# A change to a kernel

A Trainium2 kernel in raw Bass. Each change is traced through the code before it is run; then its result is given, and at the end why.

## The inputs

From the reference program:

~~~python
D_MODEL = 2048
BATCH = 1
SEQ = 256
DEPTH = 1
CTX_LEN = 256
GRID_W = 64
GLA_HEADS = 4
GLA_V_WIDTH = D_MODEL // 2
GLA_K_WIDTH = GLA_V_WIDTH // 2
GLA_HEAD_K = GLA_K_WIDTH // GLA_HEADS
GLA_HEAD_V = GLA_V_WIDTH // GLA_HEADS
GLA_GATE_RANK = 16
GLA_GATE_TEMP = 16.0
GLA_CHUNK = 64
HY_WIDTH = D_MODEL // 2
HY_EMB_DIM = 33
HY_FILTER_HIDDEN = 64
HY_N_INNER = 2
HY_FAST_DECAY = 0.3
HY_SLOW_DECAY = 1.5
HY_DECAY_TARGET = 1e-2
FFN_HIDDEN = ((8 * D_MODEL // 3 + 255) // 256) * 256
NORM_EPS = 1e-6
IN_SIZES = (GLA_K_WIDTH, GLA_K_WIDTH, GLA_V_WIDTH, GLA_GATE_RANK, GLA_GATE_RANK,
            GLA_V_WIDTH, 3 * HY_WIDTH, 2 * D_MODEL)
IN_WIDTH = sum(IN_SIZES)
IN_OFFSETS = tuple(sum(IN_SIZES[:i + 1]) for i in range(len(IN_SIZES) - 1))
CTX_COL_START = IN_SIZES[0]
CTX_COL_END = sum(IN_SIZES[:5])
kernel_name = "hybrid_gla_hyena_dit_layer"
~~~

The reference program's inputs, by name, type and shape:

~~~text
x: float32 [1, 256, 2048]
c: float32 [1, 2048]
ctx: float32 [1, 256, 2048]
c_ctx: float32 [2048]
w_ada: float32 [1, 2048, 12288]
b_ada: float32 [1, 12288]
norm_pre_mix: float32 [1, 2048]
norm_post_mix: float32 [1, 2048]
norm_pre_ffn: float32 [1, 2048]
norm_post_ffn: float32 [1, 2048]
w_in: float32 [1, 2048, 10272]
gla_wg_f: float32 [1, 16, 512]
gla_bg_f: float32 [1, 512]
gla_wg_b: float32 [1, 16, 512]
gla_bg_b: float32 [1, 512]
gla_norm: float32 [1, 256]
hy_short_w: float32 [1, 3, 3072]
hy_short_b: float32 [1, 3072]
hy_emb_w: float32 [1, 33, 64]
hy_emb_b: float32 [1, 64]
hy_mlp_w: float32 [1, 2, 64, 64]
hy_mlp_b: float32 [1, 2, 64]
hy_freq: float32 [1, 3, 64]
hy_out_w: float32 [1, 64, 2048]
hy_skip: float32 [1, 1024]
p_gla: float32 [1, 1024, 2048]
p_hy: float32 [1, 1024, 2048]
w_out: float32 [1, 2048, 2048]
ffn_gate: float32 [1, 2048, 5632]
ffn_up: float32 [1, 2048, 5632]
ffn_down: float32 [1, 5632, 2048]
~~~

## The kernel

This version passes the check below. Parts that the changes do not touch are left out, as marked.

~~~python
import math
from contextlib import ExitStack
import numpy as np
import concourse.bass as bass
from concourse import mybir
D, SEQ, CTX = 2048, 256, 256
HEADS, DK, DV, RANK = 4, 128, 256, 16
KW_, VW_ = HEADS * DK, HEADS * DV
CHUNK, TEMP = 64, 16.0
HY, EMB, HID = 1024, 33, 64
FFN = 5632
EPS = 1e-6
P = 128
KD = D // P
C_Q, C_K, C_V, C_LR = 0, KW_, 2 * KW_, 2 * KW_ + VW_
C_G = C_LR + 2 * RANK
C_ZH = C_G + VW_
C_MG = C_ZH + 3 * HY
K_ID, K_ONE, K_TRI, K_TRC, K_REL, K_FWD = 0, 128, 256, 640, 896, 1408
K_SEL = K_FWD + 1024
K_END = K_SEL + 32
def layer(nc, x, c, ctxt, c_ctx, w_ada, b_ada, n_pre_mix, n_post_mix, n_pre_ffn, n_post_ffn, w_in,
# ... lines 23 to 27 left out
    MUL, ADD, SUB = ALU.mult, ALU.add, ALU.subtract
    es = ExitStack()
    with es:
        def sem(name):
            return es.enter_context(nc.semaphore(name))
        KB = 1024
        O_RAW, O_HI, O_A2, O_ACC, O_GB = 0, 32 * KB, 48 * KB, 56 * KB, 64 * KB
        O_HX, O_RC, O_M, O_C = 72 * KB, 104 * KB, 136 * KB, 192 * KB
        O_COL = O_C + K_END * 4
        O_EVC = O_COL + 1728
# ... lines 38 to 40 left out
        es.enter_context(nc.sbuf_tensor("arena", [P, ARENA], u8))
        BASE = nc.sbuf_base - ARENA
        def at(name, off, shape, dt=f32):
            return nc.alloc_sbuf_tensor_at(name, shape, dt, offset=BASE + off)
# ... lines 45 to 50 left out
        grow = at("grow", O_GB, [P, D])
        hxc = at("hxc", O_HX, [P, 2, KD, 512], f32r)
        hx, hc = hxc[:, 0], hxc[:, 1]
        ada_raw = [at(f"ada_raw{i}", O_M + o * KB, [P, 4, 512]) for i, o in enumerate((0, 8, 48))]
# ... lines 55 to 58 left out
        filt_f = at("filt_f", O_RC + 8 * KB, [P, HY])
        filt_b = at("filt_b", O_RC + 12 * KB, [P, HY])
        kk = at("kk", O_RC + 16 * KB, [P, 2, 2, HY])
        toks = at("toks", O_M + 16 * KB, [P, 4, D])
        outw = at("outw", O_RC + 24 * KB, [HID, D])
# ... lines 64 to 69 left out
        junk = at("junk", O_GB, [P, D])
# ... lines 71 to 74 left out
        mlpw = at("mlpw", O_RAW + 25 * KB + 256, [HID, 2, HID])
        vrow1 = at("vrow1", O_RAW + 28 * KB, [P, P])
        vrow2 = at("vrow2", O_RAW + 28 * KB + 512, [112, P])
        wgz = at("wgz", O_GB + 4 * KB, [33, 1024])
        kk2 = at("kk2", O_M, [P, 2, 2, HY])
        kl = at("kl", O_M + 16 * KB, [P, 2, KW_])
        vl = at("vl", O_M + 20 * KB, [P, 2, VW_])
        kc = at("kc", O_M + 28 * KB, [P, 2, KW_])
        lr = at("lr", O_M + 32 * KB, [33, 512])
        qt = at("qt", O_M + 36 * KB, [P, HEADS, SEQ])
# ... lines 85 to 96 stand in the diff
        qq = at("qq", O_M + 4 * KB, [P, 2, 2, 2, P])
        sn = at("sn", O_M + 8 * KB, [P, 2, 3, DV])
# ... lines 99 to 105 stand in the diff
        ut = at("ut", O_RC + 16 * KB, [P, 2, HY])
        yhy = at("yhy", O_M + 40 * KB, [P, 8, SEQ])
        inv = at("inv", O_M + 16 * KB, [P, 4, SEQ])
        tf = at("tf", O_GB, [P, 4, 512])
        mg = at("mg", O_RC, [P, 32, SEQ])
        ohl = at("ohl", O_M, [P, 8, 512], f32r)
        yhl = at("yhl", O_M + 20 * KB, [P, 8, 512], f32r)
        mer = at("mer", O_HX, [P, KD, 512], f32r)
        evh = at("evh", O_M + 36 * KB, [P, 2, SEQ])
        pa = at("pa", O_M + 38 * KB, [P, 2, SEQ])
        pb = at("pb", O_M + 40 * KB, [P, 2, SEQ])
        evc = at("evc", O_EVC, [P, 2, SEQ])
        x1 = at("x1", O_RC, [P, 2, D])
        xn = at("xn", O_M, [P, 2, D])
        yt = at("yt", O_M + 16 * KB, [P, 2, D])
        evt2 = at("evt2", O_M + 36 * KB, [P, 4, SEQ])
        hx2 = at("hx2", O_HX, [P, KD, 512], f32r)
        hf = at("hf", O_M, [P, FFN // P, SEQ])
        ft = at("ft", O_M + 44 * KB, [P, 4, 512])
        hs = at("hs", O_RC + 16 * KB, [P, 4, 512], f32r)
        yo = at("yo", O_HX, [P, 2, D])
        junk2 = at("junk2", O_M, [P, 2, D])
        cp = at("cp", O_C, [P, K_END])
        col1 = at("col1", O_COL, [P, P])
        col2 = at("col2", O_COL + 512, [P, 112])
        modc = at("modc", O_COL + 960, [P, 6, KD])
# ... lines 132 to 134 left out
        st = at("st", O_COL + 1472, [P, 40])
        eps = at("eps", O_COL + 1632, [P, 1])
        ident = cp[:, K_ID:K_ID + P]
        ones = cp[:, K_ONE:K_ONE + P]
# ... lines 139 to 145 left out
        G_NORM, SH_W, SH_B, SKIP, L_B, L_F = 0, 2, 74, 98, 106, 109
        ps = es.enter_context(nc.psum_tensor("ps", [P, 4096], f32))
        def bank(b, n=1):
            return ps[:, 512 * b:512 * (b + n)]
        def halves(b, part):
            return bank(b, 2).rearrange("p (t h n) -> p t h n", t=2, h=2)[:, :, part, :]
# ... lines 152 to 167 left out
        t_sem = {e: sem(f"start_{e}") for e in "pda"}
# ... lines 169 to 172 left out
        x_sem = {e: sem(f"step_{e}") for e in "pda"}
# ... lines 174 to 183 left out
        g_silu = sem("g_silu")
# ... lines 185 to 190 left out
        c_act, c_dve, c_pe = sem("c_act"), sem("c_dve"), sem("c_pe")
# ... lines 192 to 215 left out
                return kvw_in[u % 5], 16 * (u // 5 + 1)
            return w_in_s[u % RING], 16 * ((u - NKV) // RING + 1)
        def banks_of(n):
            kind, i, _ = GROUPS[n]
            if kind in ("p", "w"):
                return 4 * (i % 2)
            return 4 + 2 * (n % 2)
        STEPS = [("lrsum", 0, 25, "apd"), ("decay", 1, 27, "pad"), ("ctxw", 0, 32, "pad"),
                 ("ctxs", 0, 35, "pa"), ("decay", 0, 37, "pad"), ("kstate", 0, 42, "pad"),
                 ("kturn", 0, 44, "pad")]
# ... lines 226 to 238 stand in the diff
            return [n for n, s in enumerate(STEPS) if s[2] == u]
        def upto(table, engine, n):
            return sum(engine in s[-1] for s in table[:n + 1])
        def enter_step(eng, me, table, sems, n):
            order = table[n][-1]
            k = order.index(me)
            for e in (order[:k] if k else "pda"):
                v = upto(table, e, n if k else n - 1)
                if v and (k or e != me):
# ... lines 248 to 256 left out
        START = [("turn", 0, "pda"), ("turn", 1, "pd")]
        START += [("sine", i, "pda") for i in range(3)]
# ... lines 259 to 281 left out
        def unit_source(u):
# ... lines 283 to 286 left out
            if kind in ("q", "g", "zh", "mg"):
                c0 = {"q": C_Q, "g": C_G, "zh": C_ZH, "mg": C_MG}[kind] + 256 * i
                return w3[:, 4 * q:4 * q + 4, c0:c0 + 256], 4
# ... lines 290 to 294 left out
        def _(sp):
# ... lines 296 to 298 left out
            for c0, c1 in ((K_ID, K_ONE + P), (K_SEL, K_END)):
                sp.dma_start(cp[:, c0:c1], k_pack[:, c0:c1]).then_inc(s_id, 16)
# ... lines 301 to 370 left out
        def _(pool):
# ... lines 372 to 376 left out
            def a2_load(a):
# ... lines 378 to 380 left out
                if a < 32:
                    c0, k, dst = 3 * D + 1024 * (a // 16), a % 16, a2k[:, a % 2, :]
                else:
                    c0, k, dst = D * A2_CHUNK[a // 32] + 1024 * (r % 2), r // 2, a2raw[:, a % 2, :]
                pool.dma_start(dst, ada[:, k, c0:c0 + 1024]).then_inc(a2_in[a % 2], 16)
            pool.wait_ge(t_sem["a"], upto(START, "a", startno("sine", 2)))
# ... lines 387 to 397 left out
            for a in range(10, 32):
                a2_load(a)
            pool.wait_ge(kv_pe, 12 * (NB - 1) + 1)
            pool.dma_start(cp[:, K_TRI:K_FWD], k_pack[:, K_TRI:K_FWD]).then_inc(s_tri, 16)
            pool.wait_ge(s_zero, 4)
            for dst, srcw in ((wgz[0:RANK, 0:KW_], wg_f), (wgz[RANK:2 * RANK, KW_:2 * KW_], wg_b),
                              (wgz[32:33, 0:KW_], bg_f), (wgz[32:33, KW_:2 * KW_], bg_b)):
                pool.dma_start(dst, srcw).then_inc(s_wgz, 16)
            pool.wait_ge(kv_ev, 12 * (NB - 1))
# ... lines 407 to 413 stand in the diff
            for a in range(51, 61):
                a2_load(a)
            pool.wait_ge(x_sem["d"], upto(STEPS, "d", stepno("dft", 3)))
            pool.dma_start(grow[:], b_ada[:, 2 * D:3 * D].broadcast_to([P, D])).then_inc(s_row[0], 16)
            for a in range(61, 64):
                a2_load(a)
            pool.wait_ge(x_sem["p"], upto(STEPS, "p", stepno("red")))
            pool.dma_start(acc[:], n_post_mix.broadcast_to([P, D])).then_inc(s_row[1], 16)
            for a in range(64, 84):
# ... lines 423 to 434 left out
        def _(act):
            mine = [0]
            def link(ins):
                mine[0] += 1
                ins.then_inc(c_act, 1)
                act.wait_ge(c_act, mine[0])
            act.wait_ge(s_zero, 1)
            for v, r0, nr in ((gla_norm, G_NORM, 2), (sh_w, SH_W, 72), (sh_b, SH_B, 24),
# ... lines 443 to 450 left out
            def start_step(name, i=0):
                enter_step(act, "a", START, t_sem, startno(name, i))
                done = t_sem["a"]
                if name == "turn":
# ... lines 455 to 459 left out
            def square(t):
# ... lines 461 to 464 left out
                link(nc.scalar.activation((junk if t < 2 else junkc)[:], toks[:, t, :], ACT.Square,
                                          accum_out=st[:, t:t + 1]))
            def rms(s_):
                nc.scalar.activation(st[:, 4 + 2 * s_:6 + 2 * s_], st[:, 2 * s_:2 * s_ + 2], ACT.Sqrt,
                                     bias=eps[:, 0:1], scale=1.0 / D).then_inc(s_rms, 1)
            def ready(func):
                nc.scalar.activation(st[:, 39:40], eps[:, 0:1], func)
            def kv_copy(idx):
                g_, s_, t = piece(0, idx)
                act.wait_ge(kv_pe, idx + 1)
                nc.scalar.activation(kvp[:, 11 - (4 * g_ + 2 * s_ + t), :], bank(idx % 4), ACT.Copy
                                     ).then_inc(kv_ev0, 1)
            def cut_high(uu):
# ... lines 478 to 480 left out
                nc.scalar.activation(hi[:, uu % 4, :], raw[:, slot_of(uu), :], ACT.Copy
                                     ).then_inc(hi_done, 1)
            def rows(b):
# ... lines 484 to 486 left out
                nc.scalar.activation(modrow[:], bank(6), ACT.Copy).then_inc(ada_rows, 1)
            def affine(k, s_, dst):
                return nc.scalar.activation(
                    dst.rearrange("p (t n) -> p t n", t=2) if dst.ndim == 2 else dst,
                    bank(4 + k % 2)[:, 256 * s_:256 * (s_ + 1)].rearrange("p (t n) -> p t n", t=2),
                    ACT.Identity, bias=modc[:, 2 + s_, k:k + 1], scale=modc[:, s_, k:k + 1])
            def first_modulate(k, s_):
                act.wait_ge(turned, 2 * s_ + k + 1)
                act.wait_ge(ada_mod, 1)
                affine(k, s_, toks[:, 2 * s_:2 * s_ + 2, P * k:P * (k + 1)]).then_inc(evt_done, 1)
            def modulate(k):
# ... lines 498 to 503 left out
                for s_ in range(2):
                    affine(k, s_, toks[:, 2 * s_:2 * s_ + 2, P * k:P * (k + 1)])
                    ins = affine(k, s_, hxc[:, s_, k, 0:256])
                ins.then_inc(evt_done, 1)
            def spectrum(m):
                act.wait_ge(spec_pe, m + 1)
                i, k, half = m // 4, m // 2 % 2, m % 2
                nc.scalar.activation(kk[:, i, k, 512 * half:512 * (half + 1)], bank(7), ACT.Copy
# ... lines 512 to 521 left out
            rows(0)
# ... lines 523 to 544 left out
            rows(1)
# ... lines 546 to 551 left out
            for b in range(1, NB):
# ... lines 553 to 562 left out
                if b < NB - 1:
                    rows(b + 1)
# ... lines 565 to 572 left out
            def evac(n):
# ... lines 574 to 576 left out
                if kind == "w":
                    for t in (1, 0):
                        if t == 0:
                            act.wait_ge(j_dve, 2 * i + 1)
                        nc.scalar.activation(xn[:, t, 1024 * i:1024 * (i + 1)],
                                             bank(b + 2 * t, 2), ACT.Square,
                                             accum_out=st[:, 12 + 2 * i + t:13 + 2 * i + t]
                                             ).then_inc(w_sq if t else ev_act, 1)
                else:
                    if n:
                        act.wait_ge(ev_dve, n)
                    if kind == "p":
                        nc.scalar.activation(evh[:], halves(b + 2, 1), ACT.Copy)
                    nc.scalar.activation(evc[:], halves(b, 1), ACT.Copy).then_inc(ev_act, 1)
# ... lines 591 to 595 left out
            def step(n):
                name, i, _, order = STEPS[n]
                enter_step(act, "a", STEPS, x_sem, n)
                done = x_sem["a"]
                flat_a = t_a[:].rearrange("p a n -> p (a n)")
                if name == "lrsum":
                    act.wait_ge(kv_pe, 12 * (NB - 1) + 1)
                    nc.scalar.activation(lrq[:], bank(7), ACT.Copy).then_inc(done, 1)
                elif name == "decay":
                    link(nc.scalar.activation(flat_a, bank(0, 4), ACT.Abs))
                    link(nc.scalar.activation(flat_a, flat_a, ACT.Exp, scale=-1.0))
                    nc.scalar.activation(flat_a, flat_a, ACT.Ln, bias=1.0).then_inc(done, 1)
                elif name in ("ctxw", "kstate"):
                    nc.scalar.activation(flat_a, bank(0, 4), ACT.Exp).then_inc(done, 1)
                elif name == "ctxs":
                    nc.scalar.activation(s0[:].rearrange("p a n -> p (a n)"), bank(0, 4), ACT.Copy
                                         ).then_inc(done, 1)
                elif name == "kturn":
                    nc.scalar.activation(kt[:].rearrange("p a n -> p (a n)"), bank(0, 2), ACT.Copy
                                         ).then_inc(done, 1)
                elif name == "cum":
                    nc.scalar.activation(ex[:].rearrange("p a b c n -> p (a b c n)"), bank(0, 2),
                                         ACT.Exp)
                    r = bank(0, 2).rearrange("p (a c n) -> p a c n", c=2, n=P)[:, :, 0, :]
# ... lines 620 to 632 stand in the diff
            for uu in range(NKV + 3, NM):
                cut_high(uu)
                done = uu - LAG
                if UNITS[done][4]:
# ... lines 637 to 646 stand in the diff
                        step(n)
            def w_square(t, half, accum):
                return nc.scalar.activation(xn[:, t, 1024 * half:1024 * (half + 1)],
                                            bank(4 * half + 2 * t, 2), ACT.Square,
                                            accum_out=st[:, accum:accum + 1])
            def x_square(t, c0, c1, accum):
                return nc.scalar.activation(xn[:, t, c0:c1], x1[:, t, c0:c1], ACT.Square,
                                            accum_out=st[:, accum:accum + 1])
            def root(dst, src, part):
                return nc.scalar.activation(st[:, dst:dst + 1], st[:, src:src + 1], ACT.Sqrt,
                                            bias=part, scale=1.0 / D)
            nc.scalar.activation(st[:, 38:39], eps[:, 0:1], ACT.Sqrt)
            cut_high(NM)
            act.wait_ge(j_dve, 3)
            link(w_square(0, 1, 14))
# ... lines 662 to 668 left out
            link(x_square(0, 0, D, 22))
            root(24, 22, eps[:, 0:1]).then_inc(j_act, 1)
# ... lines 671 to 673 left out
            link(x_square(1, 1024, D, 36))
            act.wait_ge(j_sum, 2)
            root(25, 36, st[:, 37:38]).then_inc(j_act, 1)
            for j in range(KD):
# ... lines 678 to 682 left out
                nc.scalar.activation(evt2[:, j % 4, :], bank(4 + j % 4)[:, 0:256], ACT.Identity,
                                     bias=modc[:, 5, j:j + 1], scale=modc[:, 4, j:j + 1]
# ... lines 685 to 687 left out
            def high_at(base_u, j, slot, it=None, per=16):
# ... lines 689 to 693 left out
                nc.scalar.activation(hi[:, slot, :], raw[:, uu % RING, :], ACT.Copy
                                     ).then_inc(hi_done, 1)
            def gate_up(it, j):
                high_at(NM, j, j % 4, it)
                if j in (10, 18):
# ... lines 699 to 701 left out
                    nc.scalar.activation(ft[:, 0].rearrange("p (t n) -> p t n", t=2),
                                         halves(4 * k, 1), ACT.Copy)
                    nc.scalar.activation(ft[:, 1].rearrange("p (t n) -> p t n", t=2),
                                         halves(4 * k + 2, 1), ACT.Copy).then_inc(f_act, 1)
# ... lines 706 to 712 left out
            def hidden_high(kt_i, slot, it=None):
# ... lines 714 to 720 left out
                nc.scalar.activation(hs[:, slot, 0:256], src, ACT.Copy).then_inc(hs_hi, 1)
# ... lines 722 to 734 left out
            nc.scalar.activation(st[:, 19:20], eps[:, 0:1], ACT.Sqrt)
            for t, half, finished in ((0, 1, 1), (0, 0, 1), (1, 0, 2), (1, 1, 3)):
                act.wait_ge(y_done, finished)
                if (t, half) == (0, 0):
                    act.wait_ge(y_row, 1)
                nc.scalar.activation(junk2[:, t, 1024 * half:1024 * (half + 1)],
                                     bank(4 * t + 2 * half, 2), ACT.Square,
                                     accum_out=st[:, 28 + 2 * t + half:29 + 2 * t + half]
                                     ).then_inc(y_sq, 1)
                if half != t:
                    continue
                act.wait_ge(y_sum, t + 1)
                nc.scalar.activation(st[:, 34 + t:35 + t], st[:, 32 + t:33 + t], ACT.Sqrt,
                                     bias=eps[:, 0:1], scale=1.0 / D).then_inc(e_act, 1)
        @block.vector
        def _(dve):
            mine = [0]
            V = nc.vector
            def link(ins):
                mine[0] += 1
                ins.then_inc(c_dve, 1)
                dve.wait_ge(c_dve, mine[0])
            V.memset(vrow2[:], 0.0).then_inc(s_zero, 1)
            V.memset(eps[:], EPS).then_inc(s_zero, 1)
            V.memset(csp[:], 0.0).then_inc(s_zero, 1)
            def start_step(name, i=0):
                enter_step(dve, "d", START, t_sem, startno(name, i))
                done = t_sem["d"]
                if name == "turn":
# ... lines 764 to 772 left out
                    else:
                        V.tensor_copy(col2[:], bank(5)[:, 0:112]).then_inc(done, 1)
# ... lines 775 to 805 left out
            def a2(a):
# ... lines 807 to 812 left out
                else:
# ... lines 814 to 817 left out
                    elif r < 2 and a < 96:
                        dve.wait_ge(x_sem["d"], upto(STEPS, "d", stepno("row")))
# ... lines 820 to 832 left out
            def inverse(s_):
                dve.wait_ge(s_rms, s_ + 1)
# ... lines 835 to 848 left out
            def first_features(k, s_):
                dve.wait_ge(evt_done, 2 * s_ + k + 1)
# ... lines 851 to 861 left out
            def kv_evac(b, idx):
                p = 12 * b + idx
                g_, s_, t = piece(b, idx)
                part = kvp[:, 11 - idx, :]
# ... lines 866 to 874 left out
                V.tensor_tensor(dst, bank(idx % 4), part, ADD).then_inc(kv_ev, 1)
# ... lines 876 to 930 left out
            def evac(n):
# ... lines 932 to 934 left out
                if kind == "q":
                    link(V.tensor_tensor(qt[:, 2 * i:2 * i + 2], halves(b, 0), evc[:], ADD))
                    V.tensor_scalar(qt[:, 2 * i:2 * i + 2], qt[:, 2 * i:2 * i + 2], DK ** -0.5,
                                    None, MUL).then_inc(ev_dve, 1)
                elif kind in ("g", "mg"):
                    if kind == "g":
                        dve.wait_ge(x_sem["p"], upto(STEPS, "p", stepno("ctxs")))
                    dst = (g if kind == "g" else mg)[:, 2 * i:2 * i + 2]
                    V.tensor_tensor(dst, halves(b, 0), evc[:], ADD).then_inc(ev_dve, 1)
                elif kind == "zh":
                    link(V.tensor_tensor(evc[:], halves(b, 0), evc[:], ADD))
                    part, tile0 = i // 4, 2 * (i % 4)
                    dst = (x0[:, tile0:tile0 + 2], u_[:, tile0:tile0 + 2], zc[:])[part]
                    taps = lambda k, j: col2[:, SH_W + 24 * k + j:SH_W + 24 * k + j + 1]
                    for t in range(2):
                        j = 2 * i + t
                        ins = V.tensor_scalar(dst[:, t], evc[:, t], taps(1, j),
                                              col2[:, SH_B + j:SH_B + j + 1], MUL, ADD)
                    rows = lambda a, t: a[:, t].rearrange("p (r w) -> p r w", w=64)
                    link(ins)
                    for k, a, z in ((0, slice(1, 64), slice(0, 63)), (2, slice(0, 63), slice(1, 64))):
                        for t in range(2):
                            d = rows(dst, t)[:, :, a]
                            ins = V.scalar_tensor_tensor(d, rows(evc, t)[:, :, z], taps(k, 2 * i + t),
                                                         d, MUL, ADD)
                        if k == 0 or part == 2:
                            link(ins)
                    if part == 2:
# ... lines 963 to 965 left out
                elif kind == "p":
                    dve.wait_ge(gate_done, 16)
                    V.tensor_tensor(pa[:], halves(b, 0), evc[:], ADD)
                    link(V.tensor_tensor(pb[:], halves(b + 2, 0), evh[:], ADD))
                    V.tensor_tensor(pa[:], pa[:], mg[:, 2 * i:2 * i + 2], MUL)
                    link(V.tensor_tensor(pb[:], pb[:], mg[:, KD + 2 * i:KD + 2 * i + 2], MUL))
                    link(V.tensor_tensor(pa[:], pa[:], pb[:], ADD))
                    link(V.tensor_copy(mer[:, 2 * i:2 * i + 2, 0:256], pa[:]))
                    V.tensor_tensor(mer[:, 2 * i:2 * i + 2, 256:512], pa[:],
# ... lines 975 to 979 left out
            def first_gated():
                dve.wait_ge(mm_done, last_unit(N_GRP["w"][0]) + 1)
                dve.wait_ge(x_sem["d"], upto(STEPS, "d", stepno("row")))
# ... lines 983 to 985 left out
            def step(n):
                name, i, _, order = STEPS[n]
                enter_step(dve, "d", STEPS, x_sem, n)
                done = x_sem["d"]
# ... lines 990 to 992 left out
                elif name == "red":
                    dve.wait_ge(s_row[0], 16)
                    V.tensor_tensor(grow[:], bank(0, 4), grow[:], ADD).then_inc(done, 1)
# ... lines 996 to 1008 left out
                elif name == "kstate":
                    for d in range(2):
                        ins = V.tensor_tensor(ks[:, d].rearrange("p a n -> p (a n)"), t_a[:, d, :],
                                              kl[:].rearrange("p a n -> p (a n)"), MUL)
                    ins.then_inc(done, 1)
                elif name == "kturn":
                    V.memset(sm[:], 0.0).then_inc(done, 1)
                elif name == "cum":
                    qh = qt[:, i, :].rearrange("p (t n) -> p t n", t=2)
                    kh_ = kt[:, i, :].rearrange("p (t n) -> p t n", t=2)
                    for d in range(2):
# ... lines 1020 to 1027 stand in the diff
                        for d in range(2):
                            ch = 3 - k if d else k
                            prev = sn[:, d, k - 1, :] if k else s0[:, 4 * d + i, :]
                            at_ = 64 * (ch % 2) + (0 if d else 63)
                            r = PLACE[d, k]
                            ins = V.scalar_tensor_tensor(sn[:, d, k, :], prev,
                                                         ex[:, d, ch // 2, 1, at_:at_ + 1],
                                                         ps[:, 256 * r:256 * (r + 1)], MUL, ADD)
                        if k < 2:
                            link(ins)
                    for d in range(2):
# ... lines 1039 to 1063 stand in the diff
                    f, half = i // 2, slice(512 * (i % 2), 512 * (i % 2) + 512)
                    kr, ki = kk2[:, f, 0, half], kk2[:, f, 1, half]
                    V.tensor_tensor(tf[:, 0], bank(0), kr, MUL)
                    V.tensor_tensor(tf[:, 1], bank(1), ki, MUL)
                    V.tensor_tensor(tf[:, 2], bank(0), ki, MUL)
                    link(V.tensor_tensor(tf[:, 3], bank(1), kr, MUL))
                    V.tensor_tensor(kr, tf[:, 0], tf[:, 1], SUB)
                    V.tensor_tensor(ki, tf[:, 2], tf[:, 3], ADD).then_inc(done, 1)
                elif name == "idft":
                    dve.wait_ge(ev_dve, N_GRP["zh"][-1] + 1)
                    for k in range(4):
                        ch = 4 * i + k
                        ins = V.scalar_tensor_tensor(yhy[:, ch, :], u_[:, ch, :],
                                                     col2[:, SKIP + ch:SKIP + ch + 1],
                                                     ps[:, 256 * k:256 * (k + 1)], MUL, ADD)
                    link(ins)
                    V.tensor_tensor(yhy[:, 4 * i:4 * i + 4], yhy[:, 4 * i:4 * i + 4],
                                    x0[:, 4 * i:4 * i + 4], MUL).then_inc(done, 1)
                elif name == "cut":
                    src, dst = ((ot, ohl), (yhy, yhl))[i]
                    link(V.tensor_copy(dst[:, :, 0:256], src[:]))
                    V.tensor_tensor(dst[:, :, 256:512], src[:], dst[:, :, 0:256].bitcast(f32), SUB
                                    ).then_inc(done, 1)
            for uu in range(NKV + 3, NM):
# ... lines 1088 to 1096 left out
                for n in steps_at(done):
                    if "d" in STEPS[n][3]:
                        step(n)
            def gain(t, half):
                cols = slice(1024 * half, 1024 * (half + 1))
                return V.scalar_tensor_tensor(x1[:, t, cols], yt[:, t, cols], st[:, 20 + t:21 + t],
                                              x1[:, t, cols], MUL, ADD)
            def scaled(t, half):
                cols = slice(1024 * half, 1024 * (half + 1))
                return V.tensor_scalar(xn[:, t, cols], x1[:, t, cols], st[:, 26 + t:27 + t], None, MUL)
            dve.wait_ge(ev_act, N_GRP["w"][0] + 1)
            V.tensor_scalar(st[:, 16:18], st[:, 12:14], 1.0 / D, EPS, MUL, ADD).then_inc(j_sum, 1)
# ... lines 1109 to 1112 left out
            link(V.reciprocal(st[:, 20:21], st[:, 18:19]))
# ... lines 1114 to 1120 left out
            link(V.reciprocal(st[:, 21:22], st[:, 19:20]))
# ... lines 1122 to 1125 left out
            link(V.tensor_tensor(modc[:, 4, :], bank(0)[:, 0:KD], col1[:, B_SC2:B_SC2 + KD], ADD))
            V.scalar_tensor_tensor(modc[:, 4, :], modc[:, 4, :], 1.0, col1[:, N_FFN:N_FFN + KD], ADD,
                                   MUL).then_inc(j_mod, 1)
            dve.wait_ge(j_act, 3)
            link(V.reciprocal(st[:, 26:27], st[:, 24:25]))
            dve.wait_ge(j_act, 4)
            V.tensor_scalar(st[:, 37:38], st[:, 23:24], 1.0 / D, EPS, MUL, ADD).then_inc(j_sum, 1)
# ... lines 1133 to 1135 left out
            link(V.reciprocal(st[:, 27:28], st[:, 25:26]))
# ... lines 1137 to 1139 left out
            for m in range(KD // 2):
                dve.wait_ge(n_act, 2 * m + 2)
                pair, e = slice(2 * m, 2 * m + 2), evt2[:, 2 * (m % 2):2 * (m % 2) + 2, :]
                link(V.tensor_copy(hx2[:, pair, 0:256], e))
# ... lines 1144 to 1150 left out
            def gate_up(it, j):
                low_at(NM + j, it)
                if j in (10, 18):
                    k = (j - 10) // 8
                    dve.wait_ge(f_act, it * 2 + (k + 1))
                    V.tensor_tensor(ft[:, 2].rearrange("p (t n) -> p t n", t=2), halves(4 * k, 0),
                                    ft[:, 0].rearrange("p (t n) -> p t n", t=2), ADD
                                    ).then_inc(f_add, 1)
                    V.tensor_tensor(ft[:, 3].rearrange("p (t n) -> p t n", t=2),
                                    halves(4 * k + 2, 0),
                                    ft[:, 1].rearrange("p (t n) -> p t n", t=2), ADD
# ... lines 1162 to 1184 left out
            for j in range(4, 20):
                gate_up(NG // 2 - 1, j)
                if j == 14:
                    dve.wait_ge(j_pe, 1)
                    dve.wait_ge(s_row[2], 16)
                    V.tensor_tensor(grow[:], bank(0, 4), grow[:], ADD).then_inc(s_grow, 1)
# ... lines 1191 to 1205 left out
            def finish_tile(t):
                dve.wait_ge(y_sq, 2 * t + 2)
                V.tensor_tensor(st[:, 32 + t:33 + t], st[:, 28 + 2 * t:29 + 2 * t],
                                st[:, 29 + 2 * t:30 + 2 * t], ADD).then_inc(y_sum, 1)
# ... lines 1210 to 1214 left out
                for half in range(2):
                    cols = slice(1024 * half, 1024 * (half + 1))
                    V.scalar_tensor_tensor(yo[:, t, cols], yo[:, t, cols], st[:, 12 + t:13 + t],
                                           x1[:, t, cols], MUL, ADD).then_inc(e_dve, 1)
# ... lines 1219 to 1230 left out
        def _(pe):
            mm, turn = nc.tensor.matmul, nc.tensor.transpose
            def start_step(name, i=0):
                enter_step(pe, "p", START, t_sem, startno(name, i))
                done = t_sem["p"]
                if name == "turn" and i == 0:
# ... lines 1237 to 1239 left out
                    turn(bank(4)[:, 0:P], vrow1[:], ident).then_inc(done, 1)
                elif name == "turn":
                    pe.wait_ge(s_vec, 16 * 7)
                    turn(bank(5)[:, 0:112], vrow2[:], ident[0:112, 0:112]).then_inc(done, 1)
                elif name == "sine":
                    pe.wait_ge(s_emb, 48)
                    w, v = (embw[:], ztile[:]) if i == 0 else (mlpw[:, i - 1, :], hdn[:, (i - 1) % 2, :])
                    mm(bank(7)[0:HID, 0:256], w, v, start=True, stop=True).then_inc(done, 1)
            def filter_part(m):
                if m == 0:
                    pe.wait_ge(s_win, 32)
                    pe.wait_ge(t_sem["a"], upto(START, "a", startno("sine", 2)))
                else:
                    pe.wait_ge(flt_dve, m)
                i, c0 = m // 4, HY * (m % 2) + 512 * (m // 2 % 2)
                mm(bank(7), hdn[:, 0, P * i:P * (i + 1)], outw[:, c0:c0 + 512], start=True, stop=True
                   ).then_inc(flt_pe, 1)
            def spectrum(m):
# ... lines 1258 to 1262 left out
                i, k, half = m // 4, m // 2 % 2, m % 2
# ... lines 1264 to 1268 left out
            def ada_unit(n):
# ... lines 1270 to 1272 left out
                for q in range(4):
                    ins = mm(bank(6)[32 * q:32 * q + 32, :], csp[:, 4 * (n % 4) + q, :],
                             ada_raw[n % 3][:, q, :], start=(n % 4 == 0), stop=(n % 4 == 3),
                             tile_position=(0, 32 * q))
# ... lines 1277 to 1317 left out
            def tile_products(b, uu, c0, feat, k, first, last):
                mm(bank(b), hi[:, uu % 4, c0:c0 + P], feat[:, k, :], start=first, stop=False)
                return mm(bank(b)[:, 0:256], lo[:, uu % RING, c0:c0 + P], feat[:, k, 0:256],
                          start=False, stop=last)
            def token_products(b, feat, t, k, uu, c0, first, last):
                h_, l_ = feat[:, k, P * t:P * (t + 1)], feat[:, k, 256 + P * t:256 + P * (t + 1)]
                w_h, w_l = hi[:, uu % 4, c0:c0 + 512], lo[:, slot_of(uu), c0:c0 + 512]
                mm(bank(b), h_, w_h, start=first, stop=False)
                mm(bank(b), h_, w_l, start=False, stop=False)
                return mm(bank(b), l_, w_h, start=False, stop=last)
            def kv_piece(b, idx):
                g_, s_, t = piece(b, idx)
                p, uu, feat = 12 * b + idx, 3 * b + g_, (hx, hc)[s_]
                if t == 0 and (s_ == 0 if b == 0 else idx % 4 == 0):
# ... lines 1332 to 1341 left out
            def unit(uu):
                n, kind, i, q, _ = UNITS[uu]
                b = banks_of(n)
                if q == 0:
# ... lines 1346 to 1348 left out
                    if kind == "p" and i == 0:
                        for e in "pda":
                            if e != "p":
                                pe.wait_ge(x_sem[e], upto(STEPS, e, stepno("red")))
# ... lines 1353 to 1374 left out
            def step(n):
                name, i, _, order = STEPS[n]
                enter_step(pe, "p", STEPS, x_sem, n)
                done = x_sem["p"]
                if name == "lrsum":
                    pe.wait_ge(kv_ev, 12 * (NB - 1))
                    ins = mm(bank(0)[0:32, :], sel, lrq[:], start=True, stop=True)
                elif name == "red":
                    pe.wait_ge(a2_done, 64)
                    for q in range(4):
                        ins = mm(bank(q), ones, acc[:, 512 * q:512 * (q + 1)], start=True, stop=True)
                elif name == "decay":
                    if i:
                        pe.wait_ge(s_wgz, 64)
                    for t in range(2):
                        for d in range(2):
                            ins = mm(bank(2 * t + d), lr[:, 256 * i + P * t:256 * i + P * (t + 1)],
                                     wgz[:, 512 * d:512 * (d + 1)], start=True, stop=True)
                elif name == "ctxw":
                    pe.wait_ge(s_tri, 16)
                    for d in range(2):
                        for t in range(2):
                            far = 1 - t if (t == 0) == (d == 0) else None
                            cols = slice(512 * d, 512 * (d + 1))
                            ins = mm(bank(2 * d + t), tri[d], lac[:, t, cols], start=True,
                                     stop=far is None)
                            if far is not None:
                                ins = mm(bank(2 * d + t), tri[2], lac[:, far, cols], start=False,
                                         stop=True)
                elif name == "ctxs":
                    for d in range(2):
                        for h in range(HEADS):
                            r = 4 * d + h
                            for t in range(2):
                                ins = mm(ps[:, 256 * r:256 * (r + 1)],
                                         t_b[:, d, 512 * t + P * h:512 * t + P * (h + 1)],
                                         vc[:, t, DV * h:DV * (h + 1)], start=(t == 0),
                                         stop=(t == 1))
                elif name == "kstate":
                    for d in range(2):
                        for t in range(2):
                            ins = mm(bank(2 * d + t), trc[d], la[:, t, 512 * d:512 * (d + 1)],
                                     start=True, stop=True)
                elif name == "kturn":
                    for h in range(HEADS):
                        for t in range(2):
# ... lines 1421 to 1428 stand in the diff
                            ins = mm(ps[:, c0:c0 + 256],
# ... lines 1430 to 1470 stand in the diff
                        for j in range(8):
                            ins = turn(ps[:, 1024 * t + P * j:1024 * t + P * (j + 1)],
                                       u_[:, j, P * t:P * (t + 1)], ident)
                elif name == "dft":
                    f, half = i // 2, i % 2
                    for ri in range(2):
                        for t in range(2):
                            ins = mm(bank(ri), fwd[:, t, 256 * ri + P * f:256 * ri + P * (f + 1)],
                                     ut[:, t, 512 * half:512 * (half + 1)], start=(t == 0),
                                     stop=(t == 1))
                elif name == "idft":
                    pe.wait_ge(s_inv, 16)
                    for k in range(4):
                        ch = 4 * i + k
                        for m in range(4):
                            ins = mm(ps[:, 256 * k:256 * (k + 1)],
                                     kk2[:, m % 2, m // 2, P * ch:P * (ch + 1)], inv[:, m, :],
                                     start=(m == 0), stop=(m == 3))
                ins.then_inc(done, 1)
            def column_sums():
# ... lines 1491 to 1500 stand in the diff
            start_step("sine", 0)
            pe.wait_ge(t_sem["a"], 1)
            ada_unit(0)
            keep_running(4)
            ada_unit(1)
            keep_running(4)
            start_step("sine", 1)
            turn_tokens(0, range(2))
            turn_tokens(1, range(2))
# ... lines 1510 to 1541 left out
            for uu in range(NKV, NM - 3):
                unit(uu)
                for n in steps_at(uu):
                    if "p" in STEPS[n][3]:
                        step(n)
            for t in range(2):
                for uu in range(NM - 3, NM):
                    pe.wait_ge(lo_done, uu + 1)
                    for s_ in range(2):
                        ins = token_products(4 + 2 * t + s_, mer, t, UNITS[uu][3], uu, 512 * s_, False,
# ... lines 1552 to 1572 left out
            for j in range(KD):
# ... lines 1574 to 1580 left out
                for t in range(2):
                    ins = turn(bank(4 + j % 4)[:, P * t:P * (t + 1)], xn[:, t, P * j:P * (j + 1)],
                               ident)
# ... lines 1584 to 1631 left out
            def last_products(t, half):
                for kt_i in (FFN // P - 2, FFN // P - 1):
                    pe.wait_ge(hs_lo, kt_i + 1)
                    pe.wait_ge(lo_done, NM + NF + 2 * kt_i + half + 1)
# ... lines 1636 to 1712 left out
~~~

## The check

Each version is built for the chip and then run in the instruction-level simulator with its race detector on. The run must end, and the outputs must be finite and agree with the reference within bounds. A version can fail by a data race, a semaphore race, a deadlock, NaN or inf, wrong values, a read of memory that it has not written, or a refusal by the build. The simulator fills memory that was never written with NaN and refuses most reads of bytes that still belong to an earlier tile.

## Change 1, to the kernel above

~~~diff
--- before.py
+++ after.py
@@ -85,12 +85,14 @@
         vc = at("vc", O_M + 40 * KB, [P, 2, VW_])
         g = at("g", O_M + 40 * KB, [P, 8, SEQ])
         lac = at("lac", O_M + 48 * KB, [P, 2, 1024])
+        otok = at("otok", O_M + 48 * KB, [P, 2, HEADS, DV])
         ot = at("ot", O_M + 48 * KB, [P, 8, SEQ])
+        so = at("so", O_COL + 1664, [P, 2, 2, HEADS])
         la = at("la", O_RC, [P, 2, 1024])
         s0 = at("s0", O_RC + 8 * KB, [P, 8, DV])
         ks = at("ks", O_RC + 16 * KB, [P, 2, 2, KW_])
         kt = at("kt", O_RC + 24 * KB, [P, HEADS, SEQ])
-        ssq = at("ssq", O_RC + 28 * KB, [P, HEADS, SEQ])
+        osq = at("osq", O_RC + 28 * KB, [P, 2, DV])
         t_a = at("t_a", O_M, [P, 2, 1024])
         t_b = at("t_b", O_M + 8 * KB, [P, 2, 1024])
         ex = at("ex", O_M, [P, 2, 2, 2, P])
@@ -99,7 +101,7 @@
         sm = at("sm", O_M + 14 * KB, [P, 2, 2, P])
         em = at("em", O_GB, [P, 2, 2, P])
         kh = at("kh", O_GB + 2 * KB, [P, 2, 2, P])
-        o2 = at("o2", O_GB + 4 * KB, [P, 2, SEQ])
+        sx = at("sx", O_GB + 4 * KB, [P, 2, P])
         zc = at("zc", O_GB + 6 * KB, [P, 2, SEQ])
         u_ = at("u", O_M + 28 * KB, [P, 8, SEQ])
         x0 = at("x0", O_M + 20 * KB, [P, 8, SEQ])
@@ -226,13 +228,11 @@
         for h in range(HEADS):
             STEPS += [("cum", h, 46 + 8 * h, "pad"), ("score", h, 49 + 8 * h, "pd"),
                       ("mix", h, 52 + 8 * h, "pa")]
-        STEPS += [("sumsq", 0, 79, "pda"), ("onorm", 0, 81, "d"), ("onorm", 1, 84, "d"),
-                  ("uturn", 0, 86, "pa"), ("onorm", 2, 88, "d"), ("onorm", 3, 91, "d"),
-                  ("dft", 0, 93, "pd"), ("onorm", 4, 95, "d"), ("dft", 1, 98, "pd"),
-                  ("onorm", 5, 100, "d"), ("dft", 2, 103, "pd"), ("dft", 3, 108, "pd")]
-        STEPS += [("idft", 0, 115, "pd"), ("idft", 1, 119, "pd"), ("red", 0, 124, "pd"),
+        STEPS += [("osum", 0, 79, "ad"), ("oturn", 0, 83, "pd"), ("uturn", 0, 86, "pa")]
+        STEPS += [("dft", i, 90 + 5 * i, "pd") for i in range(4)]
+        STEPS += [("idft", 0, 113, "pd"), ("idft", 1, 117, "pd"), ("red", 0, 124, "pd"),
                   ("cut", 0, 127, "d"), ("row", 0, 130, "d"), ("cut", 1, 136, "d")]
-        PLACE = {(0, 0): 0, (0, 2): 1, (1, 1): 2, (1, 2): 3, (0, 1): 4, (1, 0): 5}
+        PLACE = {(0, 0): 0, (1, 0): 2, (1, 1): 1, (0, 1): 3, (0, 2): 4, (1, 2): 5}
         def stepno(name, i=0):
             return next(n for n, s in enumerate(STEPS) if s[:2] == (name, i))
         def steps_at(u):
@@ -407,7 +407,7 @@
             for a in range(32, 51):
                 a2_load(a)
             for e in "pda":
-                pool.wait_ge(x_sem[e], upto(STEPS, e, stepno("sumsq")))
+                pool.wait_ge(x_sem[e], upto(STEPS, e, stepno("mix", HEADS - 1)))
             pool.wait_ge(s_kks, 32)
             pool.dma_start(kk2[:].rearrange("p a b n -> p (a b n)"), kk_dram).then_inc(s_kkl, 16)
             pool.dma_start(inv[:], k_inv.rearrange("k p n -> p k n")).then_inc(s_inv, 16)
@@ -620,13 +620,16 @@
                     nc.scalar.activation(em[:].rearrange("p a b n -> p (a b) n"), r, ACT.Exp,
                                          scale=-1.0).then_inc(done, 1)
                 elif name == "mix":
-                    nc.scalar.activation(ot[:, 2 * i:2 * i + 2, :],
-                                         bank(0).rearrange("p (e n) -> p e n", e=2), ACT.Copy)
-                    nc.scalar.activation(o2[:], bank(0).rearrange("p (e n) -> p e n", e=2),
-                                         ACT.Square).then_inc(done, 1)
-                elif name == "sumsq":
-                    nc.scalar.activation(ssq[:], ssq[:], ACT.Sqrt, bias=eps[:, 0:1], scale=1.0 / DV
-                                         ).then_inc(done, 1)
+                    nc.scalar.activation(otok[:, :, i, :], bank(0).rearrange("p (t n) -> p t n", t=2),
+                                         ACT.Copy)
+                    for t in range(2):
+                        ins = nc.scalar.activation(osq[:, t, :], bank(0)[:, DV * t:DV * (t + 1)],
+                                                   ACT.Square, accum_out=so[:, 0, t, i:i + 1])
+                    ins.then_inc(done, 1)
+                elif name == "osum":
+                    act.wait_ge(done, upto(STEPS, "a", n - 1))
+                    nc.scalar.activation(so[:, 1], so[:, 0], ACT.Sqrt, bias=eps[:, 0:1],
+                                         scale=1.0 / DV).then_inc(done, 1)
                 elif name == "uturn":
                     nc.scalar.activation(ut[:].rearrange("p a n -> p (a n)"), bank(0, 4), ACT.Copy
                                          ).then_inc(done, 1)
@@ -637,10 +640,10 @@
                     evac(UNITS[done][0])
                 if UNITS[done - 2][4] and UNITS[done - 2][1] == "mg":
                     gates(UNITS[done - 2][0])
-                if done in (85, 89):
-                    if done == 85:
+                if done in (77, 78):
+                    if done == 77:
                         act.wait_ge(ev_dve, N_GRP["g"][-1] + 1)
-                    part = g[:, 4 * (done // 89):4 * (done // 89) + 4]
+                    part = g[:, 4 * (done - 77):4 * (done - 77) + 4]
                     nc.scalar.activation(part, part, ACT.Silu).then_inc(g_silu, 1)
                 for n in steps_at(done):
                     if "a" in STEPS[n][3]:
@@ -1020,8 +1023,6 @@
                         for m in range(2):
                             V.tensor_tensor(qq[:, d, :, m, :], ex[:, d, :, m, :], qh, MUL)
                         ins = V.tensor_tensor(kh[:, d], em[:, d], kh_, MUL)
-                    if i:
-                        ins = V.tensor_copy(ssq[:, i - 1, :], bank(3)[:, 0:SEQ])
                     ins.then_inc(done, 1)
                 elif name == "score":
                     for k in range(3):
@@ -1039,25 +1040,24 @@
                         for t in range(2):
                             c0 = 1536 + 256 * d + P * t
                             ins = V.copy_predicated(sm[:, d, t, :], keep[d], ps[:, c0:c0 + P])
+                    link(ins)
+                    V.tensor_tensor(sx[:], sm[:, 0], sm[:, 1], ADD).then_inc(done, 1)
+                elif name == "osum":
+                    link(V.reciprocal(so[:, 1], so[:, 1]))
+                    for t in range(2):
+                        for h in range(HEADS):
+                            ins = V.tensor_scalar(otok[:, t, h, :], otok[:, t, h, :],
+                                                  so[:, 1, t, h:h + 1], None, MUL)
                     ins.then_inc(done, 1)
-                elif name == "sumsq":
-                    V.tensor_copy(ssq[:, 3, :], bank(3)[:, 0:SEQ]).then_inc(done, 1)
-                elif name == "onorm":
+                elif name == "oturn":
+                    dve.wait_ge(g_silu, 2)
                     o4 = ot[:].rearrange("p (h e) n -> p h e n", e=2)
                     g4 = g[:].rearrange("p (h e) n -> p h e n", e=2)
-                    if i < 4:
-                        ins = V.reciprocal(ssq[:, i, :], ssq[:, i, :])
-                    elif i == 4:
-                        dve.wait_ge(done, upto(STEPS, "d", n - 1))
-                        for e in range(2):
-                            ins = V.tensor_tensor(o4[:, :, e, :], o4[:, :, e, :], ssq[:], MUL)
-                    else:
-                        dve.wait_ge(done, upto(STEPS, "d", n - 1))
-                        dve.wait_ge(g_silu, 2)
-                        for e in range(2):
-                            ins = V.scalar_tensor_tensor(o4[:, :, e, :], o4[:, :, e, :],
-                                                         col2[:, G_NORM + e:G_NORM + e + 1],
-                                                         g4[:, :, e, :], MUL, MUL)
+                    p4 = bank(0, 4).rearrange("p (h e n) -> p h e n", e=2, n=SEQ)
+                    for e in range(2):
+                        ins = V.scalar_tensor_tensor(o4[:, :, e, :], p4[:, :, e, :],
+                                                     col2[:, G_NORM + e:G_NORM + e + 1],
+                                                     g4[:, :, e, :], MUL, MUL)
                     ins.then_inc(done, 1)
                 elif name == "dft":
                     dve.wait_ge(s_kkl, 16)
@@ -1421,8 +1421,6 @@
                             ins = turn(ps[:, 256 * h + P * t:256 * h + P * (t + 1)],
                                        kl[:, t, P * h:P * (h + 1)], ident)
                 elif name == "cum":
-                    if i:
-                        head_squares()
                     for d in range(2):
                         for t in range(2):
                             c0 = 512 * d + 256 * t
@@ -1430,41 +1428,38 @@
                                      la[:, t, 512 * d + P * i:512 * d + P * (i + 1)], rel[d],
                                      start=True, stop=True)
                 elif name == "score":
-                    for half in (1, 0):
-                        for (d, k), r in PLACE.items():
-                            ch = 3 - k if d else k
-                            if ch % 2 != half:
-                                continue
-                            rows, t = slice(64 * half, 64 * half + 64), ch // 2
-                            ins = mm(ps[:, 256 * r:256 * (r + 1)], ks[rows, d, t, P * i:P * (i + 1)],
-                                     vl[rows, t, DV * i:DV * (i + 1)], start=True, stop=True)
-                        if half:
+                    for (d, k), r in PLACE.items():
+                        ch = 3 - k if d else k
+                        half, t = ch % 2, ch // 2
+                        rows = slice(64 * half, 64 * half + 64)
+                        if r == 5:
+                            for d_ in range(2):
+                                for t_ in range(2):
+                                    c0 = 1536 + 256 * d_ + P * t_
+                                    mm(ps[:, c0:c0 + P], kh[:, d_, t_, :], qq[:, d_, t_, 0, :],
+                                       start=True, stop=True)
+                            pe.wait_ge(c_pe, i + 1)
+                        ins = mm(ps[:, 256 * r:256 * (r + 1)], ks[rows, d, t, P * i:P * (i + 1)],
+                                 vl[rows, t, DV * i:DV * (i + 1)], start=True, stop=True)
+                        if r == 4:
                             ins.then_inc(c_pe, 1)
-                        for d in range(2 if half else 0):
-                            for t in range(2):
-                                c0 = 1536 + 256 * d + P * t
-                                mm(ps[:, c0:c0 + P], kh[:, d, t, :], qq[:, d, t, 0, :],
-                                   start=True, stop=True)
-                        if half:
-                            pe.wait_ge(c_pe, i + 1)
                 elif name == "mix":
-                    for e in range(2):
-                        for d in range(2):
-                            for t in range(2):
-                                mm(ps[:, 256 * e + P * t:256 * e + P * (t + 1)],
-                                   vl[:, t, DV * i + P * e:DV * i + P * (e + 1)], sm[:, d, t, :],
-                                   start=(e == d == t == 0), stop=False)
-                        for d in range(2):
-                            for ch in range(4):
-                                k = 3 - ch if d else ch
-                                s_ = sn[:, d, k - 1, P * e:P * (e + 1)] if k else \
-                                    s0[:, 4 * d + i, P * e:P * (e + 1)]
-                                c0 = 256 * e + 64 * ch
-                                ins = mm(ps[:, c0:c0 + 64], s_,
-                                         qq[:, d, ch // 2, 1, 64 * (ch % 2):64 * (ch % 2) + 64],
-                                         start=False, stop=(e == d == 1 and ch == 3))
-                elif name == "sumsq":
-                    ins = head_squares()
+                    for t in range(2):
+                        mm(bank(0)[:, DV * t:DV * (t + 1)], sx[:, t, :],
+                           vl[:, t, DV * i:DV * (i + 1)], start=(t == 0), stop=False)
+                    for d in range(2):
+                        for ch in range(4):
+                            k, c0 = 3 - ch if d else ch, 64 * (ch % 2)
+                            s_ = sn[:, d, k - 1, :] if k else s0[:, 4 * d + i, :]
+                            ins = mm(bank(0)[c0:c0 + 64, DV * (ch // 2):DV * (ch // 2 + 1)],
+                                     qq[:, d, ch // 2, 1, c0:c0 + 64], s_, start=False,
+                                     stop=(d == 1 and ch >= 2),
+                                     tile_position=(0, c0))
+                elif name == "oturn":
+                    for t in range(2):
+                        for j in range(8):
+                            ins = turn(ps[:, SEQ * j + P * t:SEQ * j + P * (t + 1)],
+                                       otok[:, t, j // 2, P * (j % 2):P * (j % 2 + 1)], ident)
                 elif name == "uturn":
                     pe.wait_ge(ev_dve, N_GRP["zh"][7] + 1)
                     for t in range(2):
@@ -1491,10 +1486,6 @@
                 for j in range(KD):
                     ins = mm(bank(0)[:, j:j + 1], acc[:, P * j:P * (j + 1)], ones[:, 0:1],
                              start=True, stop=True)
-                return ins
-            def head_squares():
-                for e in range(2):
-                    ins = mm(bank(3)[:, 0:SEQ], ones, o2[:, e, :], start=(e == 0), stop=(e == 1))
                 return ins
             start_step("turn", 0)
             start_step("turn", 1)
~~~

### Trace

1. Hunks in order.
- Buffers: adds `otok` [P,2,4,256] at O_M+48K, the same bytes as `ot` and `lac`. Adds `so` [P,2,2,4] at O_COL+1664. `ssq` becomes `osq` [P,2,256] at O_RC+28K.
- `o2` becomes `sx` [P,2,128] at O_GB+4K.
- STEPS: sumsq and onorm give way to osum (79, "ad") and oturn (83, "pd"). dft moves to 90..105, idft to 113 and 117. PLACE is permuted.
- Pool: the kk2/inv loads wait for ("mix",3), not sumsq.
- ACT: mix copies bank 0 to `otok` and squares into `osq` with accum into `so`; osum takes Sqrt.
- ACT: Silu on `g` moves to units 77 and 78.
- DVE: the `ssq` copy in cum goes.
- DVE: score adds `sx`; osum scales `otok`; oturn writes `ot` from banks 0-3.
- PE: `head_squares` leaves cum.
- PE: score reordered, mix rewritten token-major, oturn added, `head_squares` deleted.

2. Space for `so`. It is 16 floats, 64 bytes: O_COL+1664..1728. `eps` ends at 1636 and O_EVC starts at O_COL+1728. It fits exactly. `otok` is 8 KiB, O_M+48K..56K, ending at O_C.

3. PE score, regions and banks. Region r is 256 columns, in bank r//2. With `ch = 3 - k if d else k`:
- (0,0): r0, ch0, half 0, bank 0.
- (1,0): r2, ch3, half 1, bank 1.
- (1,1): r1, ch2, half 0, bank 0.
- (0,1): r3, ch1, half 1, bank 1.
- (0,2): r4, ch2, half 0, bank 2.
- (1,2): r5, ch1, half 1, bank 2.

The Trainium skill, "PSUM — Partial Sum Buffer", says different row tiles must not write one bank at the same time. Banks 0 and 1 each hold one half only. Does bank 2 collide? r4 carries `ins.then_inc(c_pe, 1)` and r5 is preceded by `pe.wait_ge(c_pe, i + 1)`. There is one increment per head, so the values 1..4 match. Closed by that wait.

The score products go to columns 1536..2047, bank 3, alone. Each matmul has start and stop set, so cleared bits cost no data. The last `ins` is r5, which carries only `done`. DVE reads regions through the same PLACE.

4. PE mix, accumulation bits. The t=0 matmul has `start=True` over 128 partitions and clears the bits of all bank 0. The t=1 matmul writes columns 256..511 with `start=False`, finds them clear and overwrites, as the same PSUM page states. The eight chunk matmuls add onto partitions c0..c0+64, columns 256·(ch//2).

Shapes: `sx[:, t, :]` is [key, query] and `vl` [key, 256], giving [query, 256]. `qq` is [dk, 64] against a state [dk, 256]. `tile_position=(0, c0)` matches the output's start partition, 0 or 64. These are column tiles of one row group, so sharing a bank is allowed.

The stop flags: `d == 1 and ch >= 2` marks ch2 (partitions 0-63) and ch3 (64-127), the last matmul on each partition half. On those partitions no matmul follows a stop. Whether groups are tracked per bank or per partition is not printed.

Summing `sm[:, 0] + sm[:, 1]` first is linear and equals the old two products.

5. `sx`. DVE writes it after `link(ins)` on the last `copy_predicated`; that semaphore wait covers the read of `sm`. `done` moves to the add, which follows the `sn` writes on the in-order DVE queue. PE mix enters after DVE's count through score. The next `sx` write comes two steps later, after PE's mix has been waited on. It overlays `wgz`, last read in ("decay",0) at 37, as `o2` did, and 1 KiB stays below `zc` at O_GB+6K.

6. ACT mix. `otok[:, :, i, :]` overlays `lac`, dead since ctxw at 32. Each `so[:, 0, t, i]` is written once by `accum_out`, the form `st[:, t:t + 1]` already takes. `osq[:, t, :]` is rewritten per head. Is that write-after-write ordered? ACT's cum for head i+1 waits for PE's cum, which waited for ACT's `done` on mix i. The Copy and the t=0 Square precede the signalling Square on ACT's FIFO.

7. osum, order "ad". ACT is first and waits for p and d through n-1; the added `act.wait_ge(done, upto(STEPS, "a", n - 1))` covers its own `so[:, 0]` writes. All eight entries exist after mix 3. Sqrt(sum/256+eps) matches the old formula. DVE waits for ACT, links the reciprocal, then scales eight disjoint slices in place with [P,1] scalars. Index order [t, h] agrees on both engines.

8. oturn and the alias. PE waits for DVE's osum, then transposes `otok[:, t, j//2, 128·(j%2)..]` into column 256j+128t: j=0,t=0 gives 0; j=7,t=1 gives 1920..2047. That is banks 0-3, viewed as (h e n) with j=2h+e, matching `o4`, `g4` and G_NORM+e. DVE writes `ot` only after PE's `done` on the last transpose, so every read of `otok` has finished. `ot` is fully written under its name before ("cut",0). PE's uturn waits for DVE's oturn before reusing banks 0-3.

9. Pool wait. `kk2` covers O_M..+16K: `ex`, `qq`, `sn`, `sm`. `inv` covers +16K..20K: `kl`. Through ("mix",3), PE's count includes mix 3 (last reader of `qq`, `sn`), DVE's includes score 3 (last reader of `sm`, `ex`), ACT's includes cum 3. osum and oturn touch `so`, `otok`, `ot`, `g` among others, none in that range. Closed by the three waits.

10. Silu at 77 and 78. `done - 77` gives `g[:, 0:4]` and `g[:, 4:8]`, after the `ev_dve` wait. Two increments meet `dve.wait_ge(g_silu, 2)` at 83. Can the earlier wait deadlock? It needs DVE's last g evacuation to precede steps that need ACT past 77. The group order is left out. The names appear as q, g, zh, mg, and uturn at 86 still needs zh[7]; that unchanged wait suggests g ends far earlier.

11. Earlier dft and idft. dft 0 at 90 waits `s_kkl`, whose DMA depends on mix 3 and on `a2_load` up to 50, whose waits are left out. The load now issues earlier than before. idft 0 at 113 waits `dve.wait_ge(ev_dve, N_GRP["zh"][-1] + 1)`, an increment made by DVE's own evac. If the last zh group ended at unit 114 or 115, DVE would block itself. zh[7] is done by 86. Four more groups at 4 units (16 k-tiles, 4 per unit) end by about 102. The unit table is left out, so interleaving cannot be confirmed. `yhy` overlays `g`, last read in oturn, which comes before idft in the step chain.

12. Removed blocks. `head_squares` and the `ssq` copies held no waits. The onorm waits on `done` and `g_silu` are replaced by the link on the reciprocal in osum, the step entry and the wait in oturn. DVE cum now signals on the `kh` write for every head.

13. Weighing. No printed line gives a race, a bad count or a wrong index. The riskiest new accesses are r5's write into bank 2, closed by `pe.wait_ge(c_pe, i + 1)`, and `ot` over `otok`, closed by the "pd" entry wait. The remaining risk lies in the partition-wise stops of mix and the unseen unit timing. The forecast is a pass.

Verdict before the run: it passes the check (chance of passing: 69 in 100).

### Result

The version passed the check. It also gave the right result on a Trainium2 chip.

## Why change 1 passed

A near version failed with a data race:

~~~text
RaceCondition: Single-core race (core 0)
READ(so_94) without proper synchronization with prior op WRITE(so_94) which is Activation instruction #234, but this READ is only synchronized with Activation instructions through #232.
Prior Instruction I-1707 : ACT Activation out=[dt.float32@osq_99_set:[[512, 128], [1, 256]], dt.float32@so_94_set+3:[[16, 128], [1, 1]]] in=[dt.float32@ps_set:[[4096, 128], [1, 256]], 0, 1, 0] func=ActivationFunctionType.Square 
[cut]
~~~

From that version to this one:

~~~diff
--- before.py
+++ after.py
@@ -628,4 +628,5 @@
                     ins.then_inc(done, 1)
                 elif name == "osum":
+                    act.wait_ge(done, upto(STEPS, "a", n - 1))
                     nc.scalar.activation(so[:, 1], so[:, 0], ACT.Sqrt, bias=eps[:, 0:1],
                                          scale=1.0 / DV).then_inc(done, 1)
~~~

The change holds where ScalarE reads its own accumulator output. In "mix" the Square activations write `accum_out=so[:, 0, t, i:i + 1]`; in "osum" the Sqrt reads all of `so[:, 0]`. For the first engine of a step, `enter_step` waits only under `if v and (k or e != me)`, so ScalarE, first in "ad", skips its own semaphore. The TensorE and VectorE counts it does wait for reach ("mix",3) and ("score",3), and both precede ScalarE's Squares for head 3. Only `act.wait_ge(done, upto(STEPS, "a", n - 1))` orders those writes before the read: `done` rides on the last Square.

The near version lacked that line. Its message names a read of `so_94` racing a Square that writes `so_94_set+3`, which is `so[:, 0, 0, 3]`: head 3, t = 0. Heads 0 to 2 were covered through the TensorE wait. The text of the reading instruction is cut; the Sqrt is the only printed instruction that reads `so[:, 0]`.

The rule, that queue order on one engine does not order a read after a write, comes from the message. The Trainium skill, "VectorE: DVE Perf Modes", reports a stale read on trn2 for a ScalarE accumulator output used as the next instruction's `scale`; here it is the input instead. The near version on a chip: not run.

The trace in hindsight. Step 7 decided it, naming the own-semaphore wait before the Sqrt. Step 13 ranked the bank 2 write and the `ot` alias as riskiest and left out `so`, where the near version broke.

Step 4 holds in "the last matmul on each partition half": at d = 1 partitions 0-63 take ch0 then ch2, and 64-127 take ch1 then ch3. 

Steps 10 and 11 rested on the left-out unit table and a guess of four units per group. The result settles those waits, the stop flags of "mix" and the earlier `kk2` load for this version.

To carry over. When a new step reads a value that the same engine wrote through `accum_out` in the step before, check whether the step-entry helper skips that engine's own semaphore; if it does, and no wait on another engine covers that write, an explicit wait that covers the write, or an explicit drain, must stand before the read.
